# A change to a kernel

A Trainium2 kernel in Tile. Each change is traced through the code before it is run; then its result is given, and at the end why.

## The inputs

From the reference program:

~~~python
D_MODEL = 2048
BATCH = 1
SEQ = 256
DEPTH = 1
A_HEADS = 4
A_DK = 256
A_DV = 512
B_HEADS = 16
B_DK = 128
B_DV = 128
CONV_K = 5
CHUNK = 64
N_BRANCH = 2
D_FF = -(-8 * D_MODEL // (3 * 256)) * 256
EPS = 1e-6
ADA_SCALE = 0.5
A_QK = A_HEADS * A_DK
A_V = A_HEADS * A_DV
B_QKV = 2 * B_HEADS * B_DK + B_HEADS * B_DV
B_V = B_HEADS * B_DV
IN_SIZES = (
    A_QK,
    A_QK,
    A_V,
    A_V,
    2 * A_HEADS,
    2 * A_HEADS,
    B_QKV,
    B_V,
    2 * B_HEADS,
    2 * B_HEADS,
    N_BRANCH * D_MODEL,
)
IN_SPLITS = tuple(int(s) for s in np.cumsum(IN_SIZES)[:-1])
D_IN = int(sum(IN_SIZES))
kernel_name = 'hybrid_mlstm_gdn_bidir_block'
_drawn_inputs = setup_inputs
def setup_inputs(seed: int = 0) -> dict:
    key = jax.random.key(seed)
    ks = jax.random.split(key, 24)
    f32 = jnp.float32
    nrm = lambda k, shape, s: jax.random.normal(k, shape, f32) * s
    gain = lambda k, shape: 1.0 + 0.02 * jax.random.normal(k, shape, f32)
    dt = jnp.exp(jax.random.uniform(ks[10], (DEPTH, 2, B_HEADS), f32, np.log(1e-3), np.log(1e-1)))
    return {
        'x': nrm(ks[0], (BATCH, SEQ, D_MODEL), 1.0),
        'c': nrm(ks[1], (BATCH, D_MODEL), 1.0),
        'ada_w': nrm(ks[2], (DEPTH, D_MODEL, 6 * D_MODEL), ADA_SCALE * D_MODEL ** -0.5),
        'ada_b': nrm(ks[3], (DEPTH, 6 * D_MODEL), 0.02),
        'norm_mix_w': gain(ks[4], (DEPTH, D_MODEL)),
        'w_in': nrm(ks[5], (DEPTH, D_MODEL, D_IN), D_MODEL ** -0.5),
        'mlstm_b_i': nrm(ks[6], (DEPTH, 2, A_HEADS), 0.1),
        'mlstm_b_f': jnp.linspace(3.0, 6.0, A_HEADS, dtype=f32) + nrm(ks[7], (DEPTH, 2, A_HEADS), 0.1),
        'mlstm_norm_w': gain(ks[8], (DEPTH, A_V)),
        'gdn_conv_w': nrm(ks[9], (DEPTH, CONV_K, B_QKV), CONV_K ** -0.5),
        'gdn_A_log': jnp.log(jax.random.uniform(ks[11], (DEPTH, 2, B_HEADS), f32, 1.0, 16.0)),
        'gdn_dt_bias': dt + jnp.log(-jnp.expm1(-dt)),
        'gdn_norm_w': gain(ks[12], (DEPTH, B_V)),
        'w_branch_a': nrm(ks[13], (DEPTH, A_V, D_MODEL), A_V ** -0.5),
        'w_branch_b': nrm(ks[14], (DEPTH, B_V, D_MODEL), B_V ** -0.5),
        'w_out': nrm(ks[15], (DEPTH, D_MODEL, D_MODEL), D_MODEL ** -0.5),
        'norm_ffn_w': gain(ks[16], (DEPTH, D_MODEL)),
        'w_gate_up': nrm(ks[17], (DEPTH, D_MODEL, 2 * D_FF), D_MODEL ** -0.5),
        'w_down': nrm(ks[18], (DEPTH, D_FF, D_MODEL), D_FF ** -0.5),
        'norm_final_w': gain(ks[19], (D_MODEL,)),
    }
def setup_inputs(seed=0):
    import zlib
    import numpy as np
    out = dict(_drawn_inputs(seed))
    spreads = {}
    factors = {'norm_mix_w': 8.0,
     'mlstm_b_i': 8.0,
     'mlstm_norm_w': 8.0,
     'gdn_A_log': 3.093,
     'gdn_norm_w': 8.0,
     'norm_ffn_w': 8.0,
     'norm_final_w': 2.913}
    for name, (base, spread) in spreads.items():
        noise = np.random.default_rng([zlib.crc32(name.encode()), seed]).standard_normal(out[name].shape)
        drawn = base * np.exp(spread * noise) if base else spread * noise
        out[name] = __import__('jax').numpy.asarray(drawn.astype(out[name].dtype))
    for name, factor in factors.items():
        out[name] = (out[name] * factor).astype(out[name].dtype)
    return out
~~~

## The kernel

This version passes the check below. Parts that the changes do not touch are left out, as marked.

~~~python
from contextlib import ExitStack
import numpy as np
import concourse.bass as bass
import concourse.tile as tile
from concourse import mybir
from concourse._compat import with_exitstack
F32 = mybir.dt.float32
F32R = mybir.dt.float32r
AF = mybir.ActivationFunctionType
ALU = mybir.AluOpType
PSUM = bass.MemoryType.PSUM
P = 128
T = 256
D = 2048
KB = D // P
EPS = 1e-6
NH_A, DK_A, DV_A = 4, 256, 512
NH_B, DK_B = 16, 128
FF = 5632
FB = FF // P
KD = 11
GRP = 4
N0 = 4 + 3 * GRP
PK_ADAB = 0
PK_NMIX = 96
PK_NFFN = 112
PK_MNW = 128
PK_GNW = 144
PK_CONV = 160
PK_GB = 400
PK_ALOG = 401
PK_N = 402
CS_D = 0
CS_ID = 128
CS_SGN = 384
CS_OWN = 385
CS_NEXT = 389
CS_HALF = 393
CS_EVEN = 395
CS_ODD = 396
CS_N = 397
@with_exitstack
def hybrid_block(ctx: ExitStack, tc: tile.TileContext, xr, nfr, crow, pk_d, cst_d, ada2, ada4, win0, winb, wint, wba, wbb, wo, wgu, wd, out, dbg=None):
    nc = tc.nc
    V, S, G, PE = nc.vector, nc.scalar, nc.gpsimd, nc.tensor
    def pool(stack, name, bufs=1, **kw):
        return stack.enter_context(tc.tile_pool(name=name, bufs=bufs, **kw))
    cp = pool(ctx, "cp")
    st = pool(ctx, "st")
    acc_ps = pool(ctx, "acc_ps", 4, space=PSUM)
# ... lines 51 to 54 left out
    def big(p, dt, name):
        return p.tile([P, KB, T], dt, tag="b16", name=name)
    def tok(x, kk, t):
        if x is hh or x is hl:
            return x[:, kk // 2, t, kk % 2]
        return x[:, kk, t * P : (t + 1) * P]
    def both(x, kk):
        return x[:, kk // 2, :, kk % 2]
    def turns(a):
        return a.rearrange("p (a b) -> p b a", a=2)
    def order(ins, yes=True):
        return tc.keep_in_program_order(ins) if yes else ins
    def gps(name):
        return g_ps.tile([P, 512], F32, tag="g", name=name)
    row_c = crp.tile([P, D + 2], F32, name="crow")
    pk = cp.tile([P, PK_N], F32, name="pk")
    cst = cp.tile([P, CS_N], F32, name="cst")
    cp.tile([P, 20], F32, name="edge")
    c1 = st.tile([1, D], F32, tag="raw", bufs=3, name="c1")
# ... lines 74 to 78 left out
    ones = cp.tile([P, P], F32, name="ones")
    V.memset(ones, 1.0)
    ones1 = ones[:, 0:1]
    epsc = cp.tile([P, 1], F32, name="epsc")
    V.memset(epsc, EPS)
    mod = cp.tile([P, 96], F32, name="mod")
    V.memset(row_c[:, D:], 1.0)
    def c_row(g):
        pc_ = acc_ps.tile([P, 512], F32, tag="acc", name=f"crow{g}")
        order(PE.matmul(pc_, ones[0:1], c1[:, g * 512 : (g + 1) * 512], start=True, stop=True))
        order(S.activation(row_c[:, g * 512 : (g + 1) * 512], pc_, AF.Silu))
    def ada_part(part, row_c):
        c0 = part * KB
        for b in range(KB):
            raw = st.tile([P, D], F32, tag="raw", bufs=3, name=f"ada{part}_{b}")
            nc.sync.dma_start(raw, ada4[part - 2, b])
            V.scalar_tensor_tensor(raw, raw, 1.0, row_c[:, :D], ALU.mult, ALU.mult, accum_out=mod[:, c0 + b : c0 + b + 1])
            yield True
        V.tensor_tensor(mod[:, c0 : c0 + KB], mod[:, c0 : c0 + KB], pk[:, PK_ADAB + c0 : PK_ADAB + c0 + KB], ALU.add)
        yield True
    background = []
    count, every = [0], [0]
    def sums(n=1):
        while n and background:
            if next(background[0], None):
                n -= 1
            else:
                background.pop(0)
    def pump():
        count[0] += 1
        if every[0] and count[0] % every[0] == 0:
            sums()
    def fjob(name, src, done):
        ps = acc_ps.tile([P, 512], F32, tag="acc", name=f"acc_{name}")
        o = ps[:, :T]
        raw = st.tile([P, KB, P], F32, tag="raw", bufs=3, name=f"raw_{name}")
        nc.sync.dma_start(raw, src)
        for k0 in range(0, KB, 8):
            wh = st.tile([P, 8, P], F32R, tag="wh", bufs=3, name=f"wh_{name}_{k0}")
            wl = st.tile([P, 8, P], F32R, tag="wl", bufs=3, name=f"wl_{name}_{k0}")
            S.activation(wh, raw[:, k0 : k0 + 8], AF.Copy)
            V.tensor_tensor(wl, raw[:, k0 : k0 + 8], wh.bitcast(F32), ALU.subtract)
            for k in range(8):
                for i, x in enumerate((hh, hl)):
                    PE.matmul(o, wh[:, k], both(x, k0 + k).rearrange("p a b -> p b a"), start=k0 + k + i == 0, stop=False)
            for k in range(8):
                PE.matmul(o, wl[:, k], both(hh, k0 + k).rearrange("p a b -> p b a"), start=False, stop=k0 + k == KB - 1)
            if k0:
                pump()
                done(o.rearrange("p (b a) -> p a b", a=2))
            yield True
    def tjob(name, chunks, xh, xl, done, early=0, by_token=None, steps=1):
        raws = {}
        def halves(u, k0):
            if u not in raws:
                raws[u] = st.tile([P, 4, 512], F32, tag="raw", bufs=3, name=f"raw_{name}_{u}")
                nc.sync.dma_start(raws[u], chunks[u])
            wh = st.tile([P, 2, 512], F32R, tag="wh", bufs=3, name=f"wh_{name}_{u}_{k0}")
            wl = st.tile([P, 2, 512], F32R, tag="wl", bufs=3, name=f"wl_{name}_{u}_{k0}")
            order(S.activation(wh, raws[u][:, k0 : k0 + 2], AF.Copy), early)
            order(V.tensor_tensor(wl, raws[u][:, k0 : k0 + 2], wh.bitcast(F32), ALU.subtract), early)
            return wh, wl
        todo = [(u, k0) for u in range(len(chunks)) for k0 in (0, 2)]
        made = []
        for i, q in enumerate(todo[:early]):
            made.append(halves(*q))
            if steps > 1 or i == early - 1:
                yield True
        ps = [acc_ps.tile([P, 512], F32, tag="acc", name=f"acc_{name}_{t}") for t in range(2)]
        last = 4 * len(chunks) - 1
        if by_token:
            todo = todo[:-2]
        for n, (u, k0) in enumerate(todo):
            wh, wl = made.pop(0) if made else halves(u, k0)
            kt = [(4 * u + k0 + k, k, t) for k in range(2) for t in range(2)]
            for kk, k, t in kt:
                order(PE.matmul(ps[t], tok(xh, kk, t), turns(wh[:, k]), start=kk == 0, stop=False), early and steps > 1)
                PE.matmul(ps[t], tok(xl, kk, t), turns(wh[:, k]), start=False, stop=False)
            for kk, k, t in kt:
                PE.matmul(ps[t], tok(xh, kk, t), turns(wl[:, k]), start=False, stop=kk == last)
            if k0:
                pump()
                if u == len(chunks) - 1:
                    done(ps)
            yield True
            if early and steps > 1:
                if n + early < len(todo):
                    made.append(halves(*todo[n + early]))
                yield True
        if by_token:
            w = [halves(len(chunks) - 1, k0) for k0 in (0, 2)]
            by_token()
            for t in range(2):
                for k in range(4):
                    kk = last - 3 + k
                    wh = turns(w[k // 2][0][:, k % 2])
                    PE.matmul(ps[t], tok(xh, kk, t), wh, start=False, stop=False)
                    PE.matmul(ps[t], tok(xl, kk, t), wh, start=False, stop=False)
                for k in range(4):
                    kk = last - 3 + k
                    PE.matmul(ps[t], tok(xh, kk, t), turns(w[k // 2][1][:, k % 2]), start=False, stop=kk == last)
                done(t, ps[t])
                yield True
    def run(job):
        for _ in job:
            pass
    fills = []
    def fill(n=1):
        while n and fills:
            if next(fills[0], None):
                n -= 1
            else:
                fills.pop(0)
    def split(hi, lo, v):
        S.activation(hi, v, AF.Copy)
        V.tensor_tensor(lo, v, hi.bitcast(F32), ALU.subtract)
    bT = cp.tile([P, 2, 32], F32, name="bT")
    eT = cp.tile([P, 2, 2, 8], F32, name="eT")
    mT = cp.tile([P, 2, 2, 8], F32, name="mT")
    alpha_d = tc.dram_tile([2, NH_B, T], F32, name="alpha_d")
    mal_d = tc.dram_tile([2, NH_A, T], F32, name="mal_d")
    kq_d = [tc.dram_tile([4, P, T], F32, name=f"kq_d{h}") for h in range(NH_A)]
    v_d = [tc.dram_tile([P, 2, 512], F32, name=f"v_d{h}") for h in range(NH_A)]
    o_d = [tc.dram_tile([P, 2, 512], F32, name=f"o_d{h}") for h in range(NH_A)]
    ma_d = [tc.dram_tile([P, 2, 512], F32, name=f"ma_d{g}") for g in range(4)]
    mb_d = [tc.dram_tile([P, 2, 512], F32, name=f"mb_d{g}") for g in range(4)]
    ob_d = [tc.dram_tile([4, P, T], F32, name=f"ob_d{g}") for g in range(4)]
    inst_d = [tc.dram_tile([64, 32, 32], F32, name=f"inst_d{g}") for g in range(NH_B // GRP)]
    inv_d = [tc.dram_tile([32, 4, 16, 32], F32, name=f"inv_d{g}") for g in range(NH_B // GRP)]
    hh, hl = (bigA.tile([P, KB // 2, 2, 2, P], F32R, tag="b16", name=n) for n in ("hh", "hl"))
    evp = pool(sa, "evp", side="right")
    fr = pool(sx, "fr", side="right")
    Dm = cst[:, CS_D : CS_D + 384]
    heads, parts = {}, {}
    npad = [0]
    NB = 6
    NP_ = 4
    pads = []
    for i in range(NP_):
        pd = fr.tile([P, T + 4], F32, name=f"pad{i}")
        G.memset(pd, 0.0)
        pads.append(pd)
    def decay_load(h):
        al = parts[h][2]
        G.memset(al[:, :, 0:8], 0.0)
        G.dma_start(al[:, :, 8:], alpha_d[:, h].partition_broadcast(P))
    def gdn_conv(h, j, ps):
        if j == 0:
            al = fr.tile([P, 2, T + 8], F32, tag="al", bufs=2, name=f"al{h}")
            kq = fr.tile([P, 2, T], F32, tag="kq", bufs=2, name=f"kq{h}")
            vf = fr.tile([P, T], F32, tag="vf", bufs=2, name=f"vf{h}")
            parts[h] = (kq, vf, al)
            if ps is not None:
                decay_load(h)
        kq, vf, al = parts[h]
        cb = (16 + h, h, 32 + h)[j]
        w = [pk[:, PK_CONV + 5 * cb + i : PK_CONV + 5 * cb + i + 1] for i in range(5)]
        pd = pads[npad[0] % NP_]
        npad[0] += 1
        if ps is not None:
            S.activation(pd[:, 2 : T + 2].rearrange("p (a b) -> p a b", a=2), ps, AF.Copy)
        cv = fr.tile([P, T], F32, tag="cv", bufs=2, name=f"cv{h}_{j}")
        S.activation(cv, pd[:, 2 : T + 2], AF.Copy, scale=w[2])
        for i in (0, 1, 3, 4):
            V.scalar_tensor_tensor(cv, pd[:, i : i + T], w[i], cv, ALU.mult, ALU.add)
        S.activation(kq[:, j] if j < 2 else vf, cv, AF.Silu)
        if ps is None:
            evict(3 * h + j + 1 + NP_)
    szs = {}
    def keep(dst, fn, name):
        def done(ps):
            ev = evp.tile([P, 2, 512], F32, tag="ev", bufs=2, name=f"ev_{name}")
            for t in range(2):
                S.activation(ev[:, t], ps[t], fn)
            S.dma_start(dst, ev)
        return done
    def keep_f(dst, name):
        def done(ps):
            ev = evp.tile([P, T], F32, tag="evf", bufs=2, name=f"ev_{name}")
            S.activation(ev.rearrange("p (a b) -> p a b", a=2), ps, AF.Copy)
            S.dma_start(dst, ev)
        return done
    def z_job(g, early=0):
        def done(ps):
            szs[g] = evp.tile([P, 2, 512], F32, tag="sz", bufs=1, name=f"sz{g}")
            for t in range(2):
                S.activation(szs[g][:, t], ps[t], AF.Silu)
        return tjob(f"z{g}", [wint[g, u] for u in range(4)], hh, hl, done, early)
    def b_job(h, j):
        return fjob(f"b{h}_{j}", winb[3 * (h - GRP) + j], lambda ps: gdn_conv(h, j, ps))
    def a_qk(h, j):
        return fjob(f"a{h}_{j}", winb[36 + 4 * h + j], keep_f(kq_d[h][j], f"a{h}_{j}"))
    def a_vo(i, h):
        return tjob(
            f"{'vo'[i]}{h}", [wint[4 + 4 * i + h, u] for u in range(4)], hh, hl,
            keep((v_d, o_d)[i][h], (AF.Copy, AF.Sigmoid)[i], f"{'vo'[i]}{h}"),
        )
    def m_job(i, g):
        return tjob(
            f"m{'ab'[i]}{g}", [wint[12 + 4 * i + g, u] for u in range(4)], hh, hl,
            keep((ma_d, mb_d)[i][g], AF.Sigmoid, f"m{'ab'[i]}{g}"),
        )
    rest = [a_vo(0, h) for h in range(NH_A)]
    for i in range(4):
        rest += [m_job(1, i), a_vo(1, i)] + [a_qk(i, j) for j in range(4) if i or j == 3] + [m_job(0, i)]
    def evict(o):
        if o <= 3 * GRP:
            S.activation(pads[(o - 1) % NP_][:, 2 : T + 2], first[o], AF.Copy)
    def gates(w0, zz, first):
        evict(1)
        order(V.tensor_scalar(zz, first[0], pk[:, PK_GB : PK_GB + 1], sgn, ALU.add, ALU.mult))
        for o in range(2, NP_ + 1):
            evict(o)
        u = w0.tile([P, T], F32, name="u")
        S.activation(u, zz, AF.Abs)
        S.activation(u, u, AF.Exp, scale=-1.0)
        ea = w0.tile([P, 1], F32, name="ea")
        order(S.activation(ea, pk[:, PK_ALOG : PK_ALOG + 1], AF.Exp))
        tr = w0.tile([P, 2, T], F32, name="tr")
        G.memset(tr, 0.0)
        S.activation(tr[0:32, 0], zz[0:32], AF.Sigmoid)
        yield
        gdn_conv(0, 0, None)
        yield
        den = w0.tile([P, T], F32, name="gden")
        V.tensor_scalar(den, u, 2.0, None, ALU.add)
        V.reciprocal(den, den)
        V.tensor_tensor(u, u, den, ALU.mult)
        yield
        gdn_conv(0, 1, None)
        yield
        s2 = w0.tile([P, T], F32, name="s2")
        V.tensor_tensor(s2, u, u, ALU.mult)
        poly = w0.tile([P, T], F32, name="poly")
        V.tensor_scalar(poly, s2, 2.0 / 17, None, ALU.mult)
        for c in (15, 13, 11, 9):
            V.scalar_tensor_tensor(poly, poly, 2.0 / c, s2, ALU.add, ALU.mult)
        yield
        gdn_conv(0, 2, None)
        yield
        for c in (7, 5, 3):
            V.scalar_tensor_tensor(poly, poly, 2.0 / c, s2, ALU.add, ALU.mult)
        V.scalar_tensor_tensor(poly, poly, 2.0, u, ALU.add, ALU.mult)
        sp = w0.tile([P, T], F32, name="sp")
# ... lines 323 to 329 left out
        mm = w0.tile([P, 2, T + 1], F32, name="mm")
        G.memset(mm[64:72], 0.0)
        R = slice(64, 72)
        V.tensor_tensor_scan(mm[R, 0, 1:], fi[R], zz[R], 0.0, ALU.add, ALU.max)
        V.tensor_tensor_scan(mm[R, 1, 0:T][:, ::-1], fi[R, ::-1], zz[R, ::-1], 0.0, ALU.add, ALU.max)
        ex = w0.tile([P, 2, 3, T], F32, name="ex")
        for v, (cur, prev) in enumerate(((mm[R, 0, 1:], mm[R, 0, 0:T]), (mm[R, 1, 0:T], mm[R, 1, 1:]))):
            V.tensor_tensor(ex[R, v, 0], fi[R], prev, ALU.add)
            V.tensor_tensor(ex[R, v, 0], ex[R, v, 0], cur, ALU.subtract)
            V.tensor_scalar(ex[R, v, 1], cur, -1.0, None, ALU.mult)
            V.tensor_tensor(ex[R, v, 2], zz[R], cur, ALU.subtract)
            yield
        S.activation(ex[R], ex[R], AF.Exp)
        for v in range(2):
            r0 = 64 + 4 * v
            G.dma_start(mal_d[v], ex[r0 : r0 + 4, v, 0])
        gdn_conv(1, 0, None)
        yield
        V.tensor_copy(tr[R], ex[R, :, 2])
        V.tensor_copy(tr[96:104], ex[R, :, 1])
        ev0 = w0.tile([P, D + 2], F32, tag="ra", bufs=5, name="ev0")
        for j in range(3):
            S.activation(ev0[:, j * T : (j + 1) * T], first[13 + j], AF.Copy)
        S.dma_start(kq_d[0][0:3].rearrange("j p t -> p j t"), ev0[:, : 3 * T].rearrange("p (j t) -> p j t", j=3))
        gdn_conv(1, 1, None)
        yield
        ptr = gps("ptr")
        for v in range(2):
            for t in range(2):
                c0 = (v * 2 + t) * P
                PE.transpose(ptr[:, c0 : c0 + P], tr[:, v, t * P : (t + 1) * P], ident)
        V.tensor_copy(bT, ptr[:, 0 : 2 * P].rearrange("p (t c) -> p t c", t=2)[:, :, 0:32])
        ptv = ptr.rearrange("p (v t c) -> p v t c", v=2, t=2)
        V.tensor_scalar(eT, ptv[:, :, :, 64:72], DK_A**-0.5, None, ALU.mult)
        V.tensor_copy(mT, ptv[:, :, :, 96:104])
        gdn_conv(1, 2, None)
        yield
    with ExitStack() as s0:
        w0 = pool(s0, "w0")
        x = w0.tile([P, KB, T], F32, name="x")
        ss = w0.tile([P, 2], F32, name="ssx")
        rows = w0.tile([P, T], F32, name="rows")
        xt = []
        for t in range(2):
            xt.append(w0.tile([P, D + 2], F32, tag="ra", bufs=5, name=f"xt{t}"))
            order(nc.sync.dma_start(xt[t][:, :D], xr[:, t]))
        junk = hl.rearrange("p k a i b -> p (k a i b)")
        c_row(0)
        order(S.activation(junk[:, :D], xt[0][:, :D], AF.Square, accum_out=ss[:, 0:1]))
        for g in (1, 2, 3):
            c_row(g)
        order(V.scalar_tensor_tensor(junk[:, D : 2 * D], xt[1][:, :D], 1.0, xt[1][:, :D], ALU.mult, ALU.mult, accum_out=ss[:, 1:2]))
        order(S.activation(ss, ss, AF.Sqrt, bias=epsc, scale=1.0 / D))
        def loads(b):
            ra = [w0.tile([P, D + 2], F32, tag="ra", bufs=5, name=f"ra{b}_{i}") for i in range(2)]
            raw = st.tile([P, N0, P], F32, tag="raw", bufs=3, name=f"raw0_{b}")
            for i in range(2):
                order(nc.sync.dma_start(ra[i], ada2[b, :, i]))
            order(nc.sync.dma_start(raw, win0[b]))
            return ra, raw
        def scale(b, ra):
            m2 = w0.tile([P, 2], F32, tag="m2", bufs=3, name=f"m2_{b}")
            f = pk[:, PK_NMIX + b : PK_NMIX + b + 1]
            order(V.scalar_tensor_tensor(ra[0], ra[0], f, row_c, ALU.mult, ALU.mult, accum_out=m2[:, 0:1]))
            return m2
        def shift(ra, m2):
            order(V.scalar_tensor_tensor(ra[1], ra[1], 1.0, row_c, ALU.mult, ALU.mult, accum_out=m2[:, 1:2]))
        ra, raw = loads(0)
        m2 = scale(0, ra)
        order(V.reciprocal(ss, ss))
        dg = w0.tile([P, T], F32, name="dgx")
        for t in range(2):
            order(V.tensor_scalar(dg[:, t * P : (t + 1) * P], ident, ss[:, t : t + 1], None, ALU.mult))
        shift(ra, m2)
        for b2 in range(KB // 2):
            px = gps(f"pxx{b2}")
            for e in range(2):
                for t in range(2):
                    order(PE.transpose(px[:, e * T + t * P : e * T + (t + 1) * P], xt[t][:, (2 * b2 + e) * P : (2 * b2 + e + 1) * P], ident))
            order(S.activation(x[:, 2 * b2 : 2 * b2 + 2], px.rearrange("p (e t) -> p e t", e=2), AF.Copy))
        prow = acc_ps.tile([P, 512], F32, tag="acc", name="prow")
        order(PE.matmul(prow[:, :T], ones, dg, start=True, stop=True))
        order(S.activation(rows, prow[:, :T], AF.Copy))
        banks = [acc_ps.tile([P, 512], F32, tag="acc", name=f"first{i}") for i in range(4)]
        banks += [gps(f"first{i}") for i in range(4, 8)]
        first = [banks[o // 2][:, (o % 2) * T : (o % 2 + 1) * T] for o in range(N0)]
        for b in range(KB):
            if b:
                ra, raw = loads(b)
                m2 = scale(b, ra)
            order(V.scalar_tensor_tensor(x[:, b], x[:, b], m2[:, 0:1], rows, ALU.mult, ALU.mult))
            if b:
                shift(ra, m2)
            order(S.activation(x[:, b], x[:, b], AF.Identity, bias=m2[:, 1:2]))
            two = lambda a: a.rearrange("p (a b) -> p a b", a=2)
            order(S.activation(both(hh, b), two(x[:, b]), AF.Copy))
            for bb in ((b - 1,) if b < KB - 1 else (b - 1, b)):
                if bb >= 0:
                    order(V.tensor_tensor(both(hl, bb), two(x[:, bb]), both(hh, bb).bitcast(F32), ALU.subtract))
            for o in range(N0):
                PE.matmul(
                    first[o], raw[:, o], x[:, b], start=b == 0 and o % 2 == 0, stop=b == KB - 1 and o % 2 == 1
                )
        zj = z_job(0, 3)
        next(zj)
        fills[:] = [zj] + rest
        zz = w0.tile([P, T], F32, name="zz")
        for i, _ in enumerate(gates(w0, zz, first)):
            fill(2 if i in (4, 6, 8, 10) else 1)
    bk = pool(sx, "bk")
    own, nxt, half = cst[:, CS_OWN : CS_OWN + 4], cst[:, CS_NEXT : CS_NEXT + 4], cst[:, CS_HALF : CS_HALF + 2]
    even, odd = cst[:, CS_EVEN : CS_EVEN + 1], cst[:, CS_ODD : CS_ODD + 1]
    ccs = [bk.tile([P, 2, 2, P], F32, name=f"cc{i}") for i in range(NB)]
    R = bk.tile([P, 2, 8, 32], F32, name="R")
    X = bk.tile([P, 2, 8, 2, 32], F32, name="X")
    UL = bk.tile([P, 2, 8, P], F32, name="UL")
    for a in ccs + [X, UL]:
        G.memset(a, 0.0)
    uus = {}
    def gdn_phase1(h):
        if h < GRP:
            decay_load(h)
        kq, vf, al = parts.pop(h)
        dec = fr.tile([P, 2, 384], F32, tag="dec", bufs=1, name=f"dec{h}")
        af, ab = al[:, 0, 8:], al[:, 1, 8:]
        V.tensor_tensor_scan(dec[:, 0, 0:256], af, Dm[:, 128:384], 0.0, ALU.mult, ALU.add)
        V.tensor_tensor_scan(dec[:, 0, 256:384], af[:, P:], ident, 0.0, ALU.mult, ALU.add)
        V.tensor_tensor_scan(dec[:, 1, 0:256][:, ::-1], ab[:, ::-1], Dm[:, 0:256][:, ::-1], 0.0, ALU.mult, ALU.add)
        V.tensor_tensor_scan(
            dec[:, 1, 256:384][:, ::-1], ab[:, 0:P][:, ::-1], ident[:, ::-1], 0.0, ALU.mult, ALU.add
        )
        sq = fr.tile([P, 2, T], F32, tag="sqkq", bufs=1, name=f"sqkq{h}")
        S.activation(sq, kq, AF.Square)
        vps = gps(f"vps{h}")
        for t in range(2):
            PE.transpose(vps[:, t * P : (t + 1) * P], vf[:, t * P : (t + 1) * P], ident)
        for c in range(4):
            PE.matmul(
                vps[:, 256 + c : 257 + c], sq[:, c // 2, (c % 2) * P : (c % 2 + 1) * P], ones1, start=True, stop=True
            )
        yield
        sm = bk.tile([P, 12], F32, tag="sm", bufs=NB + 1, name=f"sm{h}")
        r4, sig, nsg = sm[:, 0:4], sm[:, 4:8], sm[:, 8:12]
        nn = fr.tile([P, 8], F32, tag="nn", bufs=2, name=f"nn{h}")
        S.activation(nn[:, 0:4], vps[:, 256:260], AF.Sqrt, bias=epsc)
        V.reciprocal(r4, nn[:, 0:4])
        V.tensor_tensor(nn[:, 4:6], r4[:, 0:2], r4[:, 0:2], ALU.mult)
        beta = bT[:, :, h::16]
        sg3, ns3 = (a.rearrange("p (t d) -> p t d", t=2) for a in (sig, nsg))
        rk2 = nn[:, 4:6].unsqueeze(2).broadcast_to([P, 2, 2])
        V.tensor_tensor(sg3, beta, rk2, ALU.mult)
        V.tensor_scalar(nsg, sig, -1.0, None, ALU.mult)
        vv = bk.tile([P, 2, P], F32, tag="vv", bufs=NB, name=f"vv{h}")
        for t in range(2):
            S.activation(vv[:, t], vps[:, t * P : (t + 1) * P], AF.Copy, scale=nn[:, t : t + 1])
        mi = fr.tile([P, 4, P], F32, tag="mi", bufs=1, name=f"mi{h}")
        mb = fr.tile([P, 2, P], F32, tag="mb", bufs=1, name=f"mb{h}")
        gg = bk.tile([P, 2, P], F32, tag="gg", bufs=NB, name=f"gg{h}")
        at = bk.tile([P, 2, 384], F32, tag="at", bufs=NB, name=f"at{h}")
        for t in range(2):
            ks = gps(f"ks{h}_{t}")
            PE.matmul(ks, kq[:, 0, t * P : (t + 1) * P], kq, start=True, stop=True)
            kk, qk = ks[:, 0:T], ks[:, T:]
            dg = kk[:, t * P : (t + 1) * P]
            fdiag = dec[:, 0, 0:P] if t == 0 else dec[:, 0, 256:384]
            bdiag = dec[:, 1, 256:384] if t == 0 else dec[:, 1, P:256]
            V.scalar_tensor_tensor(mi[:, t], dg, ns3[:, t, 0:1], fdiag, ALU.mult, ALU.mult)
            V.scalar_tensor_tensor(mb[:, t], dg, ns3[:, t, 1:2], bdiag, ALU.mult, ALU.mult)
            if t == 0:
                V.tensor_tensor(gg[:, 0], kk[:, P:], dec[:, 0, P:256], ALU.mult)
                V.tensor_tensor(at[:, 0, 0:256], qk, dec[:, 0, 0:256], ALU.mult)
                V.tensor_tensor(at[:, 1, 256:384], qk[:, 0:P], dec[:, 1, 256:384], ALU.mult)
            else:
                V.tensor_tensor(gg[:, 1], kk[:, 0:P], dec[:, 1, 0:P], ALU.mult)
                V.tensor_tensor(at[:, 0, 256:384], qk[:, P:], dec[:, 0, 256:384], ALU.mult)
                V.tensor_tensor(at[:, 1, 0:256], qk, dec[:, 1, 0:256], ALU.mult)
        V.transpose(mi[:, 2:4].rearrange("p t c -> p (t c)"), mb.rearrange("p t c -> p (t c)"))
        g, hl_ = divmod(h, GRP)
        if g not in uus:
            uus[g] = bk.tile([64, 32, 32], F32, tag="uu", bufs=1, name=f"uu{g}")
        inst = inst_d[g][16 * hl_ : 16 * hl_ + 16]
        for b in range(4):
            G.dma_start(
                inst[4 * b : 4 * b + 4].rearrange("x j i -> j x i"), mi[32 * b : 32 * b + 32, :, 32 * b : 32 * b + 32]
            )
        G.dma_start(uus[g][16 * hl_ : 16 * hl_ + 16], inst)
        cc = ccs[h % NB]
        for b in range(4):
            r0, c0 = 32 * b, 32 * (b ^ 1)
            S.activation(cc[r0 : r0 + 32, 0, :, c0 : c0 + 32], (mb if b % 2 else mi)[r0 : r0 + 32, 0:2, c0 : c0 + 32], AF.Copy)
        for b in range(2):
            r0, c0 = 64 * b, 64 * (b ^ 1)
            S.activation(cc[r0 : r0 + 64, 1, :, c0 : c0 + 64], (mb if b else mi)[r0 : r0 + 64, 0:2, c0 : c0 + 64], AF.Copy)
        heads[h] = (cc, gg, at, vv, r4, sg3)
        yield
    def gdn_invert(g):
        uu = uus.pop(g)
        tmp = bk.tile([64, 256], F32, tag="utmp", bufs=1, name=f"utmp{g}")
        inv = inv_d[g].rearrange("j b (x h) i -> h (b x) j i", h=GRP)
        def store(rows):
            for e in range(GRP):
                G.dma_start(inv[e, :, rows], uu[16 * e : 16 * e + 16, rows])
        yield
        order(V.memset(uu.rearrange("p j i -> p (j i)")[:, ::33], 1.0))
        size = 0
        for i in range(30, 0, -1):
            w = 31 - i
            t3 = tmp[:, 0 : i * w].rearrange("p (j c) -> p j c", j=i)
            order(V.tensor_tensor(
                t3,
                uu[:, 0:i, i : i + 1].broadcast_to([64, i, w]),
                uu[:, i : i + 1, i + 1 :].broadcast_to([64, i, w]),
                ALU.mult,
            ))
            order(V.tensor_tensor(uu[:, 0:i, i + 1 :], uu[:, 0:i, i + 1 :], t3, ALU.add))
            if i == 16:
                store(slice(16, 32))
            size += i * w + 125
            if size > 720:
                size = 0
                yield
        store(slice(0, 16))
    def gdn_blocks(g):
        cg = bk.tile([P, 2, 512], F32, tag="uu", bufs=1, name=f"cg{g}")
        for b in range(4):
            G.dma_start(cg[32 * b : 32 * b + 32, 0], inv_d[g][:, b].rearrange("j x i -> j (x i)"))
        yield
        order(V.transpose(cg[:, 1], cg[:, 0]))
        F_, Bt, Ft, B_ = (cg[:, i // 2, (i % 2) * 256 : (i % 2 + 1) * 256].rearrange("p (m c) -> p m c", m=8) for i in range(4))
        def mix(dst, a, ca, b, cb):
            order(V.tensor_scalar(dst, b, cb, None, ALU.mult))
            order(V.scalar_tensor_tensor(dst, a, ca, dst, ALU.mult, ALU.add))
        mix(R[:, 0], Ft, even, Bt, odd)
        mix(R[:, 1], B_, even, F_, odd)
        yield
        for i, ab in enumerate(((Ft, Bt), (B_, F_))):
            for b in range(4):
                r = slice(32 * b, 32 * b + 32)
                order(S.activation(X[r, i, :, b % 2], ab[b // 2][r], AF.Copy))
            yield
        for i, a in enumerate((F_, B_)):
            for b in range(4):
                r = slice(32 * b, 32 * b + 32)
                order(S.activation(UL[r, i, :, r], a[r], AF.Copy))
            yield
    def gdn_phase2(g, p):
        hd = [heads.pop(4 * g + 2 * p + e) for e in range(2)]
        te = [(t, e) for t in range(2) for e in range(2)]
        hs = slice(2 * p, 2 * p + 2)
        X4 = X.rearrange("p k (t h) q c -> p k t h q c", t=2)
        UL4 = UL.rearrange("p k (t h) c -> p k t h c", t=2)
        m4 = lambda a: a.rearrange("p (t h c) -> p t h c", t=2, h=2)
        p1 = gps(f"p1_{g}_{p}")
        pt0 = bk.tile([P, 4, P], F32, tag="pt", bufs=2, name=f"pt0_{g}_{p}")
        for i, (t, e) in enumerate(te):
            PE.matmul(p1[:, i * 32 : (i + 1) * 32], hd[e][0][:, 0, t], R[:, 0, 4 * t + 2 * p + e], start=True, stop=True)
        V.tensor_tensor(
            pt0.rearrange("p m (b c) -> p m b c", b=4),
            p1[:, 0:P].rearrange("p (m c) -> p m c", m=4).unsqueeze(2).broadcast_to([P, 4, 4, 32]),
            nxt.unsqueeze(1).unsqueeze(3).broadcast_to([P, 4, 4, 32]), ALU.mult,
        )
        yield
        p2 = gps(f"p2_{g}_{p}")
        for i, (t, e) in enumerate(te):
            PE.matmul(p2[:, i * 32 : (i + 1) * 32], pt0[:, i], R[:, 1, 4 * t + 2 * p + e], start=True, stop=True)
        E_ = p2[:, 0:P]
        Et = bk.tile([P, P], F32, tag="Et", bufs=1, name=f"Et{g}_{p}")
        V.transpose(Et, E_)
        S.activation(X4[32:64, 1, :, hs, 0], m4(E_[32:64]), AF.Copy)
        S.activation(X4[64:96, 1, :, hs, 1], m4(E_[64:96]), AF.Copy)
        S.activation(X4[32:64, 0, :, hs, 0], m4(Et[0:32]), AF.Copy)
        S.activation(X4[64:96, 0, :, hs, 1], m4(Et[96:128]), AF.Copy)
        yield
        p3 = gps(f"p3_{g}_{p}")
        pt1 = bk.tile([P, 4, P], F32, tag="pt", bufs=2, name=f"pt1_{g}_{p}")
        for i, (t, e) in enumerate(te):
            PE.matmul(p3[:, i * 64 : (i + 1) * 64], hd[e][0][:, 1, t], X[:, 0, 4 * t + 2 * p + e], start=True, stop=True)
        V.tensor_tensor(
            pt1.rearrange("p m (b c) -> p m b c", b=2),
            p3[:, 0 : 2 * P].rearrange("p (m c) -> p m c", m=4).unsqueeze(2).broadcast_to([P, 4, 2, 64]),
            half.unsqueeze(1).unsqueeze(3).broadcast_to([P, 4, 2, 64]), ALU.mult,
        )
        for b in range(4):
            c = 32 * (b ^ 1)
            S.activation(UL4[32 * b : 32 * b + 32, b % 2, :, hs, c : c + 32], m4(E_[32 * b : 32 * b + 32]), AF.Copy)
        yield
        p4 = gps(f"p4_{g}_{p}")
        for i, (t, e) in enumerate(te):
            PE.matmul(p4[:, i * 64 : (i + 1) * 64], pt1[:, i], X[:, 1, 4 * t + 2 * p + e], start=True, stop=True)
        S.activation(UL4[0:64, 0, :, hs, 64:128], m4(p4[0:64, 0 : 2 * P]), AF.Copy)
        V.tensor_copy(UL4[64:128, 1, :, hs, 0:64], m4(p4[64:128, 0 : 2 * P]))
        yield
        z = bk.tile([P, 2, 4, P], F32, tag="z", bufs=1, name=f"z{g}_{p}")
        r = bk.tile([P, 2, 2, P], F32, tag="r", bufs=1, name=f"r{g}_{p}")
        pair4 = lambda ps: ps.rearrange("p (e k c) -> p e k c", e=2, k=2)
        def apply(name, rhs, t0, t1):
            ps = pair4(gps(f"{name}_{g}_{p}"))
            for e in range(2):
                PE.matmul(ps[:, e, 0], UL4[:, 0, t0, 2 * p + e], rhs(e)[:, 0], start=True, stop=True)
                PE.matmul(ps[:, e, 1], UL4[:, 1, t1, 2 * p + e], rhs(e)[:, 1], start=True, stop=True)
            for e in range(2):
                sg3 = hd[e][5]
                S.activation(z[:, e, t0], ps[:, e, 0], AF.Copy, scale=sg3[:, t0, 0:1])
                S.activation(z[:, e, 2 + t1], ps[:, e, 1], AF.Copy, scale=sg3[:, t1, 1:2])
        apply("pa", lambda e: hd[e][3], 0, 1)
        yield
        pb = pair4(gps(f"pb_{g}_{p}"))
        for e in range(2):
            for i in range(2):
                PE.matmul(pb[:, e, i], hd[e][1][:, i], z[:, e, 3 * i], start=True, stop=True)
            V.tensor_tensor(r[:, e], hd[e][3][:, ::-1], pb[:, e], ALU.subtract)
        yield
        apply("pc", lambda e: r[:, e], 1, 0)
        yield
        po2 = gps(f"po_{g}_{p}")
        px = gps(f"px_{g}_{p}")
        for e in range(2):
            at, zz_ = hd[e][2], z[:, e]
            po = po2[:, 2 * e * P : 2 * (e + 1) * P]
            PE.matmul(po[:, 0:P], at[:, 0, 0:P], zz_[:, 0], start=True, stop=False)
            PE.matmul(po[:, 0:P], at[:, 1, 256:384], zz_[:, 2], start=False, stop=False)
            PE.matmul(po[:, 0:P], at[:, 1, 0:P], zz_[:, 3], start=False, stop=True)
            PE.matmul(po[:, P : 2 * P], at[:, 0, P:256], zz_[:, 0], start=True, stop=False)
            PE.matmul(po[:, P : 2 * P], at[:, 0, 256:384], zz_[:, 1], start=False, stop=False)
            PE.matmul(po[:, P : 2 * P], at[:, 1, P:256], zz_[:, 3], start=False, stop=True)
        ons = []
        for e in range(2):
            h, hl_ = 4 * g + 2 * p + e, 2 * p + e
            po, r4 = po2[:, 2 * e * P : 2 * (e + 1) * P], hd[e][4]
            ons.append(gdn_norm(g, h, hl_, po, r4))
        yield
        for e, on in enumerate(ons):
            h, hl_ = 4 * g + 2 * p + e, 2 * p + e
            for t in range(2):
                PE.transpose(px[:, (2 * e + t) * P : (2 * e + t + 1) * P], on[:, t], ident)
            obt = bk.tile([P, T], F32, tag="obt", bufs=2, name=f"obt{h}")
            S.activation(obt, px[:, e * T : (e + 1) * T], AF.Copy, scale=pk[:, PK_GNW + h : PK_GNW + h + 1])
            S.dma_start(ob_d[g][hl_], obt)
        yield
    def gdn_norm(g, h, hl_, po, r4):
        on = bk.tile([P, 2, P], F32, tag="on", bufs=2, name=f"on{h}")
        so = bk.tile([P, 6], F32, tag="so", bufs=2, name=f"so{h}")
# ... lines 672 to 679 left out
        sz = szs[g]
        for t in range(2):
            V.scalar_tensor_tensor(
                on[:, t], po[:, t * P : (t + 1) * P], so[:, 4 + t : 5 + t], sz[:, t, hl_ * P : (hl_ + 1) * P], ALU.mult, ALU.mult
            )
        return on
    def steps(*gens):
        gens = list(gens)
        while gens:
            gens = [g for g in gens if next(g, "end") != "end"]
            if gens:
                yield
    def drive(gen, n=2):
        for _ in gen:
            fill(n)
    def stream(h0):
        todo = []
        def piece():
            for q in list(todo):
                q[0] -= 1
                if not q[0]:
                    todo.remove(q)
                    next(heads1[q[1]])
        for h in range(h0, min(h0 + 2, NH_B)):
            for j in range(3):
                for _ in b_job(h, j):
# ... lines 706 to 712 left out
        while True:
            fill(1)
            yield True
    heads1 = {h: gdn_phase1(h) for h in range(NH_B)}
    after = (0, 1, 2, 1, 2, 2, 2, 2, 4, 0)
    last = (0, 1, 2, 1, 2, 2, 1, 1, 3, 0)
# ... lines 719 to 727 left out
    def invert(g):
        gen = gdn_invert(g)
        next(gen)
        fill(4)
        for _ in gen:
            fill(1)
# ... lines 734 to 761 left out
    pool(sc, "edgeC").tile([P, 56], F32, name="edgeC")
# ... lines 763 to 765 left out
    def o_load(g):
        o4 = ml.tile([P, 4, T], F32, tag="o4", bufs=2, name=f"o4_{g}")
        G.dma_start(o4, ob_d[g].rearrange("h p t -> p h t"))
        return o4
    def o_split(g, o4):
        order(S.activation(obh[:, 4 * g : 4 * g + 4], o4, AF.Copy))
        order(V.tensor_tensor(obl[:, 4 * g : 4 * g + 4], o4, obh[:, 4 * g : 4 * g + 4].bitcast(F32), ALU.subtract))
    def mlstm(h):
        kq = ml.tile([P, 4, T], F32, tag="mkq", bufs=2, name=f"mkq{h}")
        G.dma_start(kq, kq_d[h].rearrange("j p t -> p j t"))
        vt = ml.tile([P, 2, DV_A], F32, tag="vt", bufs=2, name=f"vt{h}")
        G.dma_start(vt, v_d[h])
        so = ml.tile([P, 2, DV_A], F32, tag="so", bufs=2, name=f"sgo{h}")
        G.dma_start(so, o_d[h])
        bc = ml.tile([P, 2, T], F32, tag="bc", bufs=2, name=f"bc{h}")
# ... lines 781 to 783 left out
        dec = ml.tile([P, 2, 384], F32, tag="mdec", bufs=2, name=f"mdec{h}")
# ... lines 785 to 818 left out
        dn = ml.tile([P, 2, 2], F32, tag="dn", bufs=2, name=f"dn{h}")
# ... lines 820 to 823 left out
        hs = ml.tile([P, 2, DV_A], F32, tag="hs", bufs=2, name=f"hs{h}")
        sq = ml.tile([P, DV_A], F32, tag="sqh", bufs=2, name=f"sqh{h}")
        ss = ml.tile([P, 2], F32, tag="ssh", bufs=2, name=f"ssh{h}")
# ... lines 827 to 856 left out
    def y_b(g):
        gt = ml.tile([P, 2, 512], F32, tag="gt", bufs=2, name=f"gtb{g}")
        nc.sync.dma_start(gt, mb_d[g])
        def done(ps):
            for t in range(2):
                V.tensor_tensor(mg[:, t, g * 512 : (g + 1) * 512], gt[:, t], ps[t], ALU.mult)
        return tjob(f"yb{g}", [wbb[g, u] for u in range(4)], obh, obl, done)
    def y_a(g, mgh, mgl):
        gt = ml.tile([P, 2, 512], F32, tag="gt", bufs=2, name=f"gta{g}")
# ... lines 866 to 882 left out
    def y_bs():
        for g in range(4):
            yield from y_b(g)
# ... lines 886 to 901 left out
    pool(sd, "edgeD", side="right").tile([P, 48], F32, name="edgeD")
# ... lines 903 to 905 left out
    mg = mgp.tile([P, 2, D], F32, name="mg")
# ... lines 907 to 925 left out
    x1 = xp.tile([P, 2, D], F32, name="x1")
    S.dma_start(x1, xr)
    def row(part, dst, rp):
        for g in range(4):
            dg = rp.tile([P, 4, P], F32, tag="dg", bufs=2, name=f"dg{part}_{g}")
            for e in range(4):
                c = part * KB + 4 * g + e
                V.tensor_scalar(dg[:, e], ident, mod[:, c : c + 1], None, ALU.mult)
            pr = gps(f"row{part}_{g}")
            PE.matmul(pr, ones, dg.rearrange("p e c -> p (e c)"), start=True, stop=True)
            S.activation(dst[:, g * 512 : (g + 1) * 512], pr, AF.Copy)
    gm = wp.tile([P, D], F32, name="gm")
    row(2, gm, wp)
    def residual(t, g, ps, gate, ss, rp, hold=False):
        c = slice(g * 512, (g + 1) * 512)
        tm = rp.tile([P, 512], F32, tag="tm", bufs=2, name=f"tm{ss.name}_{t}_{g}")
        order(V.tensor_tensor(tm, ps, gate[:, c], ALU.mult), hold)
        order(V.tensor_tensor(x1[:, t, c], x1[:, t, c], tm, ALU.add), hold)
        order(S.activation(tm, x1[:, t, c], AF.Square, accum_out=ss[:, t, g : g + 1]), hold)
    def root():
        order(S.activation(rs1[:, 2:3], ones1, AF.Sqrt))
    def token_rstd(ss, rs, t):
        r = rs[:, t : t + 1]
        order(V.tensor_reduce(r, ss[:, t], mybir.AxisListType.X, ALU.add))
        order(S.activation(r, r, AF.Sqrt, bias=epsc, scale=1.0 / D))
        order(V.reciprocal(r, r))
    ss1 = xp.tile([P, 2, 4], F32, name="ss1")
    rs1 = xp.tile([P, 3], F32, name="rs1")
    sgs, later, xns, hfs = {}, {}, {}, {}
    class Late:
        def __init__(self, key):
            self.key = key
        def __getitem__(self, i):
            return later[self.key][i]
    def gate_done(j):
        def done(ps):
            sgs[j] = later["pool"].tile([P, 2, 512], F32, tag="sg", bufs=2, name=f"sg{j}")
            for t in range(2):
                S.activation(sgs[j][:, t], ps[t], AF.Silu)
        return done
    def gate(j):
        return tjob(f"gt{j}", [wgu[j, 0, u] for u in range(4)], Late("h"), Late("l"), gate_done(j), 0 if j else 2, steps=2)
    gt0 = gate(0)
    affn = xp.tile([P, KB], F32, name="affn")
    for g in range(4):
        def done_o(*a, g=g):
            for t, ps in [a] if g == 3 else enumerate(a[0]):
                residual(t, g, ps, gm, ss1, wp, g == 3)
                if g == 3:
                    token_rstd(ss1, rs1, t)
# ... lines 976 to 991 left out
    pool(ctx, "edgeF").tile([P, 56], F32, name="edgeF")
# ... lines 993 to 995 left out
    hfh = hp.tile([P, KB, T], F32R, name="hfh")
    hfl = hp.tile([P, KB, T], F32R, name="hfl")
    later.update(pool=hp, h=hfh, l=hfl)
    ffh = fp.tile([P, FB, T], F32R, name="ffh")
    ffl = fp.tile([P, FB, T], F32R, name="ffl")
    def normed(q, t, parts, eng):
        if q not in xns:
            xns[q] = hp.tile([P, 2, 512], F32, tag="sg", bufs=2, name=f"xn{q}")
        o, i = xns[q][:, t, parts], x1[:, t, q * 512 + parts.start : q * 512 + parts.stop]
        if eng is V:
            order(V.tensor_scalar(o, i, rs1[:, t : t + 1], None, ALU.mult))
        else:
            order(S.activation(o, i, AF.Copy, scale=rs1[:, t : t + 1]))
    def moved(b):
        px = gps(f"pxn{b}")
        for t in range(2):
            f = b % 4 * P
            order(PE.transpose(px[:, t * P : (t + 1) * P], xns[b // 4][:, t, f : f + P], ident))
        hfs[b] = hp.tile([P, T], F32, tag="hf", bufs=2, name=f"hf{b}")
        f, m = affn[:, b : b + 1], mod[:, 3 * KB + b : 3 * KB + b + 1]
        if b % 2 and b > 2:
            order(S.activation(hfs[b], px[:, 0:T], AF.Identity, scale=f, bias=m))
        else:
            order(V.tensor_scalar(hfs[b], px[:, 0:T], f, m, ALU.mult, ALU.add))
        order(S.activation(hfh[:, b], hfs[b], AF.Copy))
    def low(b):
        order(V.tensor_tensor(hfl[:, b], hfs.pop(b), hfh[:, b].bitcast(F32), ALU.subtract))
# ... lines 1023 to 1061 left out
    gf = dp.tile([P, D], F32, name="gf")
    nf = dp.tile([P, D], F32, name="nf")
# ... lines 1064 to 1066 left out
    ss2 = xp.tile([P, 2, 4], F32, name="ss2")
    rs2 = xp.tile([P, 2], F32, name="rs2")
# ... lines 1069 to 1084 left out
        def done_d(*a, g=g):
            for t, ps in [a] if g == 3 else enumerate(a[0]):
                residual(t, g, ps, gf, ss2, dp, g == 3)
                if g == 3:
                    finish(t)
# ... lines 1090 to 1093 left out
def _blocks(w, nb, kb=KB):
    k, n = w.shape
    return np.ascontiguousarray(w.reshape(kb, P, nb, P).transpose(2, 1, 0, 3))
def _groups(w):
    k, n = w.shape
    a = w.reshape(k // 512, 4, P, n // 512, 256, 2).transpose(3, 0, 2, 1, 5, 4)
    return np.ascontiguousarray(a).reshape(n // 512, k // 512, P, 4, 512)
def _fm(v):
    return v.reshape(-1, P).T
def _arrays(x, c, ada_w, ada_b, norm_mix_w, w_in, mlstm_b_i, mlstm_b_f, mlstm_norm_w, gdn_conv_w,
# ... lines 1104 to 1129 left out
    parts = []
    for h in range(NH_B):
        for s in (1, 0, 2):
            parts.append(col(6160 + s * 2048 + h * P))
# ... lines 1134 to 1165 left out
def kernel(**inputs):
# ... lines 1167 to 1170 left out
    args = [
        nc.dram_tensor(name, a.shape, mybir.dt.from_np(a.dtype), kind="ExternalInput").ap() for name, a in arrays.items()
    ]
    args.append(nc.dram_tensor("outT", (P, 2, D), F32, kind="ExternalOutput").ap())
# ... lines 1175 to 1180 left out
~~~

## The check

Each version is built for the chip and then run in the instruction-level simulator with its race detector on. The run must end, and the outputs must be finite and agree with the reference within bounds. A version can fail by a data race, a semaphore race, a deadlock, NaN or inf, wrong values, a read of memory that it has not written, or a refusal by the build. The simulator fills memory that was never written with NaN and refuses most reads of bytes that still belong to an earlier tile. Tile gives a tile its slot at its first write; tiles of one tag take their slots in the order in which the code first writes them, while other ready work may be reordered; a deadlock over slots is found when the kernel is built.

## Change 1, to the kernel above

~~~diff
--- before.py
+++ after.py
@@ -446,6 +446,7 @@
     for a in ccs + [X, UL]:
         G.memset(a, 0.0)
     uus = {}
+    uus0 = {}
     def gdn_phase1(h):
         if h < GRP:
             decay_load(h)
@@ -524,6 +525,7 @@
         yield
     def gdn_invert(g):
         uu = uus.pop(g)
+        uus0[g] = uu
         tmp = bk.tile([64, 256], F32, tag="utmp", bufs=1, name=f"utmp{g}")
         inv = inv_d[g].rearrange("j b (x h) i -> h (b x) j i", h=GRP)
         def store(rows):
@@ -553,6 +555,8 @@
         cg = bk.tile([P, 2, 512], F32, tag="uu", bufs=1, name=f"cg{g}")
         for b in range(4):
             G.dma_start(cg[32 * b : 32 * b + 32, 0], inv_d[g][:, b].rearrange("j x i -> j (x i)"))
+            for e in range(GRP):
+                G.dma_start(cg[32 * b : 32 * b + 32, 0].rearrange("j (x h i) -> j x h i", x=4, h=4)[:, :, e], uus0[g][16 * e + 4 * b : 16 * e + 4 * b + 4].rearrange("x j i -> j x i"))
         yield
         order(V.transpose(cg[:, 1], cg[:, 0]))
         F_, Bt, Ft, B_ = (cg[:, i // 2, (i % 2) * 256 : (i % 2 + 1) * 256].rearrange("p (m c) -> p m c", m=8) for i in range(4))
~~~

### Trace

1. The hunks, in order.
   - Hunk 1 adds `uus0 = {}`, a Python dict. It allocates no memory.
   - Hunk 2 adds `uus0[g] = uu` in `gdn_invert`. It keeps a handle to the tile that `uus.pop(g)` returns: `[64, 32, 32]` F32, pool `bk`, tag `uu`, `bufs=1`.
   - Hunk 3 adds four DMAs after each of the four loads in `gdn_blocks`, sixteen per group, on the GpSimd queue. Each reads `uus0[g]` and writes part of `cg[..., 0]`. `cg` is `[P, 2, 512]` F32, pool `bk`, tag `uu`, `bufs=1`.

2. Hunks 1 and 2: is the name set before it is read? `gdn_invert(g)` fills `uus0[g]` in its first step, before its first `yield`. The stores inside `gdn_invert` fill `inv_d[g]`, which `gdn_blocks(g)` loads. The call to `gdn_blocks` is in lines left out; since its load needs that DRAM data in the passing version, the entry should exist by then. The Python handle itself has no lifetime rule.

3. Destination shape of hunk 3. `cg[32b:32b+32, 0]` is [32, 512]. With `x=4, h=4` the inner `i` is 512/16 = 32, and `[:, :, e]` gives [32, 4, 32]. For b=0, e=0 this is partitions 0..31, columns x*128 + i. For b=3, e=3 it is partitions 96..127, columns x*128 + 96 + i. The original load takes `inv_d[g][:, b]`, whose 16 entries were stored as `(x h)`, so column (4x+h)*32+i. The layouts agree and the ranges are in bounds.

4. Source shape of hunk 3. `uus0[g][16e+4b : 16e+4b+4]` is [4, 32, 32]; rearranged it is [32, 4, 32]. The last trip, e=3, b=3, takes partitions 60..63 of 64. The counts match. However, the partition axis `x` now stands second, behind `j`. The Trainium skill's DMA page says that an SBUF-side pattern whose non-leading dim steps partitions builds and runs but mis-addresses, because the partition comes from dim 0 only. In the passing kernel the similar `x j i -> j x i` is applied to `inst`, which is DRAM. So on this operand the values would be wrong, provided execution gets that far.

5. Which slot do `uu` and `cg` use? A `[64, 32, 32]` F32 tile holds 32*32*4 = 4096 bytes per partition; `cg` holds 2*512*4 = 4096 bytes. Both carry `tag="uu", bufs=1` in pool `bk`, so there is exactly one slot and `cg` of group g takes it over from `uu` of group g.

6. Does the passing version close that handover? There, the last accessors of `uu` are the `order(V.tensor_tensor(...))` steps and the stores `G.dma_start(inv[e, :, rows], uu[...])`. All write `uu` itself, `tmp` or DRAM; none touches `cg`. `uu` can be released when they finish, and the first load into `cg` then gets the slot. The data survives through `inv_d[g]`.

7. The same handover after the change, g=0, b=0.
   - The first write of `cg` is `G.dma_start(cg[0:32, 0], inv_d[0][:, 0]...)`. It needs the single `uu` slot, therefore the release of `uu0`.
   - A tile's release depends on all of its accessors. The accessors of `uu0` now include the sixteen added DMAs.
   - The added DMA for b=0, e=0 reads `uu0` and writes `cg`. It overlaps the bytes of the first load, so it also follows that load, and it needs `cg` to hold a slot.
   - Thus: first load of `cg` waits for release of `uu0`; that release waits for the added DMA; the added DMA waits for the first load of `cg`.

8. Could reordering break the loop? Running the added DMA ahead of the load does not help: its own destination is `cg`, so it would itself be the first write and need the slot that its source still occupies. A middle trip (b=1, e=2) and the last (b=3, e=3) add the same pair. With `bufs=1` no second slot exists for both tiles to be live. The next group's `uus[1]` only queues for the slot later.

9. Could it become a read of stale bytes instead? That would need `uu0` released while a traced reader is outstanding. The added reads go through the same tile handle and so count among its accessors, which rules that order out.

10. Ranking. The slot cycle of step 7 holds for group 0 on every schedule and is found while the kernel is built. The mis-addressed source of step 4 would give wrong values, but only in a running kernel, so it comes second. Forecast: the build stops on a deadlock over the one `uu` slot.

Verdict before the run: it deadlocks (chance of passing: 2 in 100).

### Result

The version deadlocked.

~~~text
DeadlockException: Deadlock detected!
Tile dec5_2762 (needed by I-2763, InstTensorScalarPtr from kernel.py::456) is waiting for a slot of tag 'dec' of pool 'fr' (bufs=1); all of that tag's slots are held by dec4_2487.
Tile al7_3189 (needed by I-3192, InstMemset from kernel.py::223) is waiting for a slot of tag 'al' of pool 'fr' (bufs=2); all of that tag's slots are held by al5_2474, al6_2954.
Tile cg0_1960 (needed by I-1961, InstDMACopy from kernel.py::557) is waiting for a slot of tag 'uu' of pool 'bk' (bufs=1); all of that tag's slots are held by uu0_1234.
Tile sqkq5_2767 (needed by I-2768, InstActivation from kernel.py::463) is waiting for a slot of tag 'sqkq' of pool 'fr' (bufs=1); all of that tag's slots are held by sqkq4_2492.
Tile kq6_2955 (needed by I-2966, InstActivation from kernel.py::244) is waiting for a slot of tag 'kq' of pool 'fr' (bufs=2); all of that tag's slots are held by kq4_2232, kq5_2475.
Tile cv6_2_3112 (needed by I-3113, InstActivation from kernel.py::241) is waiting for a slot of tag 'cv' of pool 'fr' (bufs=2); all of that tag's slots are held by cv6_0_2960, cv6_1_3038.
Tile sz1_3757 (needed by I-3758, InstActivation from kernel.py::265) is waiting for a slot of tag 'sz' of pool 'evp' (bufs=1); all of that tag's slots are held by sz0_894.
Tile acc_b8_0_4105 (needed by I-4112, InstMatmult from kernel.py::123) is waiting for a slot of tag 'acc' of pool 'acc_ps' (bufs=4); all of that tag's slots are held by acc_o1_0_4053, acc_o1_1_4054, acc_z1_0_3592, acc_z1_1_3593.
Tile wh_b8_1_8_4238 (needed by I-4240, InstActivation from kernel.py::119) is waiting for a slot of tag 'wh' of pool 'st' (bufs=3); all of that tag's slots are held by wh_b8_0_0_4108, wh_b8_0_8_4151, wh_b8_1_0_4195.
Tile ada2_1_4425 (needed by I-4426, InstDMACopy from kernel.py::94) is waiting for a slot of tag 'raw' of pool 'st' (bufs=3); all of that tag's slots are held by raw_b8_1_4193, raw_b8_2_4289, raw_b9_0_4367.
[cut]
~~~

## Trying a fix

Step 7: cg0_1960 waits at I-1961 for the one uu slot, held by uu0_1234; the other printed waits follow, and the list is cut. One repair is another slot for cg; st's raw tag has three of 8192 bytes. Step 4's source needs one partition per DMA.

~~~diff
--- before.py
+++ after.py
@@ -553,9 +553,11 @@
         store(slice(0, 16))
     def gdn_blocks(g):
-        cg = bk.tile([P, 2, 512], F32, tag="uu", bufs=1, name=f"cg{g}")
+        cg = st.tile([P, 2, 512], F32, tag="raw", bufs=3, name=f"cg{g}")
         for b in range(4):
             G.dma_start(cg[32 * b : 32 * b + 32, 0], inv_d[g][:, b].rearrange("j x i -> j (x i)"))
             for e in range(GRP):
-                G.dma_start(cg[32 * b : 32 * b + 32, 0].rearrange("j (x h i) -> j x h i", x=4, h=4)[:, :, e], uus0[g][16 * e + 4 * b : 16 * e + 4 * b + 4].rearrange("x j i -> j x i"))
+                for x_ in range(4):
+                    q = 16 * e + 4 * b + x_
+                    G.dma_start(cg[32 * b : 32 * b + 32, 0].rearrange("j (x h i) -> j x h i", x=4, h=4)[:, x_ : x_ + 1, e], uus0[g][q : q + 1].rearrange("x j i -> j x i"))
         yield
         order(V.transpose(cg[:, 1], cg[:, 0]))
~~~

uu can now be released after its reads while cg sits in a raw slot, and no SBUF space is added. The printed weight jobs likely keep at most two raw tiles live, so three slots should suffice, though the left-out schedule could hold more. Each of 64 small DMAs per group reads one partition, so no source dimension steps partitions. The remaining risk is how a one-partition source led by j is lowered or tracked. Chance of passing: 72 in 100.

The patched version was refused by the build.

~~~text
ValueError: I-1962: neuron-cc cannot compile the DMA traced at kernel.py:561. Its source access pattern on uu0_1234 is [[32, 32], [1, 32]] ([step, count] in elements, after Bass reshaped it to match the other side), starting at element 0. Dim 0 has a step of 32, but dim 0 on SB visits partitions, which are 1024 elements apart in this tensor. To stay inside one partition, make that partition dim 0 with a count of 1 and put the steps in later dims, for example tile[p : p + 1, :].rearrange("o (a b) -> o a b", b=...). To visit several partitions, step a multiple of 1024 elements, or issue one DMA for each step of dim 0.
  line 1183, in kernel: r = _run(nc, [arrays], core_ids=[0])
~~~

### A second try, on top of the first

The first slot fault no longer shows. The patch fell short on step 4's source: I-1962 reads uu0_1234 as [[32, 32], [1, 32]], so dim 0 steps 32 elements where partitions lie 1024 apart. Splitting by x_ removed the partition steps from the later dims, but "x j i -> j x i" still put j first, and cg has j on partitions. Both sides need partitions in dim 0, so j must reach uu's partitions before the DMAs. With uu copied to i-major order, V.transpose exchanges j with the partition inside each 32-block. Copying back gives uu partition 32s+j, entry c, element i, where the old partition was 32s+c. Head e then lies at s = e // 2, c = 16 * (e % 2) + 4 * b + x. Four x entries form one DMA, as the change wanted.

~~~diff
--- before.py
+++ after.py
@@ -553,11 +553,15 @@
         store(slice(0, 16))
     def gdn_blocks(g):
+        uw = uus0[g]
+        sw = st.tile([64, 2, 1024], F32, tag="raw", bufs=3, name=f"sw{g}")
+        V.tensor_copy(sw[:, 0].rearrange("p (i j) -> p j i", i=32), uw)
+        V.transpose(sw[:, 1], sw[:, 0])
+        V.tensor_copy(uw, sw[:, 1].rearrange("p (i c) -> p c i", i=32))
         cg = st.tile([P, 2, 512], F32, tag="raw", bufs=3, name=f"cg{g}")
         for b in range(4):
             G.dma_start(cg[32 * b : 32 * b + 32, 0], inv_d[g][:, b].rearrange("j x i -> j (x i)"))
             for e in range(GRP):
-                for x_ in range(4):
-                    q = 16 * e + 4 * b + x_
-                    G.dma_start(cg[32 * b : 32 * b + 32, 0].rearrange("j (x h i) -> j x h i", x=4, h=4)[:, x_ : x_ + 1, e], uus0[g][q : q + 1].rearrange("x j i -> j x i"))
+                s_, q = 32 * (e // 2), 16 * (e % 2) + 4 * b
+                G.dma_start(cg[32 * b : 32 * b + 32, 0].rearrange("j (x h i) -> j x h i", x=4, h=4)[:, :, e], uw[s_ : s_ + 32, q : q + 4])
         yield
         order(V.transpose(cg[:, 1], cg[:, 0]))
~~~

Each source now visits 32 uu partitions in dim 0 and matches the destination's [32, 4, 32]. The staging tile takes 8192 bytes, exactly a raw slot, and its last use precedes cg's first write, so cg adds at most one long-lived raw tile. uu is rewritten only after its stores by tracked dependencies. The risks are the left-out schedule of raw tiles and the transpose of a 64-partition, 1024-column operand, though its 32-block form already appears in cg. Chance of passing: 80 in 100.

The patched version passed the check.

The run confirms that raw slots are enough for cg and that the exchanged layout gives right values, since the sixteen direct DMAs per group write last on cg's bytes; it was not run on a chip. The patch cures both faults. The first try's sentence that step 4's source needs one partition per DMA was wrong: each direct DMA of the last patch reads 32 partitions. Nor did j have to reach uu's partitions first, as the second try says: the refusal also names one DMA for each step of dim 0. The forecasts' count of live raw tiles rested partly on left-out lines. Given up is uu's original layout after the stores, and sw and cg now occupy slots that the weight loads use.

## Why change 1 failed

The rule that decides the case is Tile's: a tile is released after all its accessors, and a tile gets its slot at its first write. With one slot, no copy can run directly between two tiles of the tag, in any order. Before the change, the data reached `cg` only through `inv_d[g]`, so no instruction accessed both tiles.

The runs showed a second fault. Dim 0 of an SBUF operand of a DMA visits partitions, so it has to step whole rows of the tile, here 1024 elements. The rearrangement `x j i -> j x i` puts `j` there, with a step of 32. In the passing kernel that rearrangement is applied to `inst`, which is DRAM, where no dimension stands for partitions.

An exchange of partition and free index can be made by an engine, as `V.transpose` does, on the DRAM side, or, as the message says, with one DMA for each step of dim 0.

On a chip. The build stops while the instructions are being ordered, so no program exists and nothing reaches a chip.

The trace in hindsight. The forecast was right. Step 7 decided it, with step 5 supplying the single shared slot. Recounted: 32*32*4 and 2*512*4 are both 4096 bytes, four times four DMAs are sixteen, and the last source trip takes partitions 48+12 to 63.

Step 2 rested on the left-out call of `gdn_blocks`; I-1961 is the `inv_d` load, which comes before the first lookup of `uus0[0]`, but the message also names later instructions such as I-2763, so the lookup raised no error and `uus0[0]` existed.

Step 4 pointed at the right operand but expected it to build and give wrong values. The change's own source was not run once the slot cycle was gone. The first try's source, rearranged the same way with one partition, was refused by the build for its dim 0. The change's source has the same step of 32 in dim 0, so by the message's rule it would be refused as well; step 10 repeats step 4's error where it expects wrong values in a running kernel. The patched version takes `uw[s_ : s_ + 32, q : q + 4]`, with partitions in dim 0.

To carry over. When a change adds a copy between two tiles, check whether they share a tag: with bufs=1 the source cannot be released until the copy has run, and the destination cannot get its slot until the source is released. Then check that dim 0 of each SBUF side of a DMA still steps partitions after every rearrange.
